# A change to a kernel

A Trainium2 kernel in Tile. Each change is traced through the code before it is run; then its result is given, and at the end why.

## The reference

~~~python
import jax, jax.numpy as jnp
from jax import lax
import numpy as np
D_MODEL = 1024
BATCH = 1
SEQ = 1024
DEPTH = 1
N_HEADS = 8
HEAD_DIM = 64
ATTN_WIDTH = N_HEADS * HEAD_DIM
IDX_HEADS = 8
IDX_DIM = 64
TOPK_MAX = 256
Q_BLOCK = 128
POOL_WINDOWS = (2, 4, 8, 16)
POOL_GROUPS = len(POOL_WINDOWS)
POOL_GROUP_DIM = 128
POOL_WIDTH = POOL_GROUPS * POOL_GROUP_DIM
D_FF = 2816
ROPE_THETA = 10000.0
EPS = 1e-6
SPLITS = (ATTN_WIDTH, HEAD_DIM, HEAD_DIM, IDX_HEADS * IDX_DIM, IDX_DIM, IDX_HEADS,
          POOL_WIDTH, D_MODEL, D_MODEL)
D_IN = sum(SPLITS)
SPLIT_POINTS = [int(c) for c in np.cumsum(SPLITS)[:-1]]
kernel_name = "hybrid_dsa_pool_macaron_block"
def rms_norm(x, g):
    xf = x.astype(jnp.float32)
    y = xf * lax.rsqrt(jnp.mean(xf * xf, axis=-1, keepdims=True) + EPS)
    return (y * g.astype(jnp.float32)).astype(x.dtype)
def rope_tables(positions, dim):
    inv_freq = ROPE_THETA ** (-jnp.arange(0, dim, 2, dtype=jnp.float32) / dim)
    ang = positions.astype(jnp.float32)[..., None] * inv_freq
    return jnp.cos(ang), jnp.sin(ang)
def apply_rope(x, cos, sin):
    xf = x.astype(jnp.float32)
    half = xf.shape[-1] // 2
    x1, x2 = xf[..., :half], xf[..., half:]
    return jnp.concatenate([x1 * cos - x2 * sin, x2 * cos + x1 * sin], axis=-1).astype(x.dtype)
def swiglu(h, w1, w3, w2):
    return (jax.nn.silu(h @ w1) * (h @ w3)) @ w2
def dsa_attention(q, k, v, qi, ki, wi, topk):
    B, S = q.shape[0], q.shape[1]
    n_blocks = S // Q_BLOCK
    scale = HEAD_DIM ** -0.5
    idx_scale = (IDX_DIM ** -0.5) * (IDX_HEADS ** -0.5)
    key_pos = jnp.arange(S)
    gather = jax.vmap(lambda t, i: t[i])
    def block(bi):
        start = bi * Q_BLOCK
        qb = lax.dynamic_slice_in_dim(q, start, Q_BLOCK, axis=1)
        qib = lax.dynamic_slice_in_dim(qi, start, Q_BLOCK, axis=1)
        wib = lax.dynamic_slice_in_dim(wi, start, Q_BLOCK, axis=1)
        qpos = start + jnp.arange(Q_BLOCK)
        causal = key_pos[None, :] <= qpos[:, None]
        dots = jnp.einsum('bqhd,bsd->bqhs', qib, ki).astype(jnp.float32)
        score = jnp.einsum('bqhs,bqh->bqs', jax.nn.relu(dots), wib.astype(jnp.float32)) * idx_scale
        score = jnp.where(causal[None], score, -jnp.inf)
        _, sel = lax.top_k(score, topk)
        valid = sel <= qpos[None, :, None]
        ks = gather(k, sel)
        vs = gather(v, sel)
        logits = jnp.einsum('bqhd,bqkd->bqhk', qb, ks).astype(jnp.float32) * scale
        logits = jnp.where(valid[:, :, None, :], logits, -jnp.inf)
        p = jax.nn.softmax(logits, axis=-1).astype(v.dtype)
        return jnp.einsum('bqhk,bqkd->bqhd', p, vs)
    out = lax.map(block, jnp.arange(n_blocks))
    return out.transpose(1, 0, 2, 3, 4).reshape(B, S, N_HEADS * HEAD_DIM)
def multiscale_pool(u, w, b, scale):
    B, S = u.shape[0], u.shape[1]
    ug = u.reshape(B, S, POOL_GROUPS, POOL_GROUP_DIM)
    count_base = jnp.arange(1, S + 1, dtype=jnp.float32)[None, :, None]
    outs = []
    for g, win in enumerate(POOL_WINDOWS):
        xg = ug[:, :, g].astype(jnp.float32)
        c = jnp.cumsum(xg, axis=1)
        lag = jnp.pad(c[:, :-win], ((0, 0), (win, 0), (0, 0)))
        mean = (c - lag) / jnp.minimum(count_base, float(win))
        outs.append(mean - xg)
    pooled = jnp.stack(outs, axis=2).astype(u.dtype)
    mixed = jnp.einsum('bsgc,gcd->bsgd', pooled, w) + b
    return mixed.reshape(B, S, POOL_WIDTH) * scale
def setup_inputs(seed: int = 0) -> dict:
    key = jax.random.key(seed)
    ks = jax.random.split(key, 24)
    L = DEPTH
    f32 = jnp.float32
    def nrm(k, shape, fan_in):
        return jax.random.normal(k, shape, f32) * (fan_in ** -0.5)
    def gain(k, shape):
        return 1.0 + 0.02 * jax.random.normal(k, shape, f32)
    return {
        "x": jax.random.normal(ks[0], (BATCH, SEQ, D_MODEL), f32),
        "positions": jnp.broadcast_to(jnp.arange(SEQ, dtype=jnp.int32), (BATCH, SEQ)),
        "ffn1_norm": gain(ks[1], (L, D_MODEL)),
        "ffn1_w1": nrm(ks[2], (L, D_MODEL, D_FF), D_MODEL),
        "ffn1_w3": nrm(ks[3], (L, D_MODEL, D_FF), D_MODEL),
        "ffn1_w2": nrm(ks[4], (L, D_FF, D_MODEL), D_FF),
        "mix_norm": gain(ks[5], (L, D_MODEL)),
        "w_in": nrm(ks[6], (L, D_MODEL, D_IN), D_MODEL),
        "q_norm": gain(ks[7], (L, HEAD_DIM)),
        "k_norm": gain(ks[8], (L, HEAD_DIM)),
        "pool_w": nrm(ks[9], (L, POOL_GROUPS, POOL_GROUP_DIM, POOL_GROUP_DIM), POOL_GROUP_DIM),
        "pool_b": 0.02 * jax.random.normal(ks[10], (L, POOL_GROUPS, POOL_GROUP_DIM), f32),
        "pool_scale": gain(ks[11], (L, POOL_WIDTH)),
        "proj_attn": nrm(ks[12], (L, ATTN_WIDTH, D_MODEL), ATTN_WIDTH),
        "proj_pool": nrm(ks[13], (L, POOL_WIDTH, D_MODEL), POOL_WIDTH),
        "w_out": nrm(ks[14], (L, D_MODEL, D_MODEL), D_MODEL),
        "ffn2_norm": gain(ks[15], (L, D_MODEL)),
        "ffn2_w1": nrm(ks[16], (L, D_MODEL, D_FF), D_MODEL),
        "ffn2_w3": nrm(ks[17], (L, D_MODEL, D_FF), D_MODEL),
        "ffn2_w2": nrm(ks[18], (L, D_FF, D_MODEL), D_FF),
    }
def reference(x, positions, ffn1_norm, ffn1_w1, ffn1_w3, ffn1_w2, mix_norm, w_in, q_norm, k_norm,
              pool_w, pool_b, pool_scale, proj_attn, proj_pool, w_out,
              ffn2_norm, ffn2_w1, ffn2_w3, ffn2_w2):
    B, S = x.shape[0], x.shape[1]
    topk = min(TOPK_MAX, S // 4)
    cos, sin = rope_tables(positions, HEAD_DIM)
    cos_h, sin_h = cos[:, :, None, :], sin[:, :, None, :]
    for l in range(DEPTH):
        x = x + 0.5 * swiglu(rms_norm(x, ffn1_norm[l]), ffn1_w1[l], ffn1_w3[l], ffn1_w2[l])
        h = rms_norm(x, mix_norm[l])
        z = h @ w_in[l]
        q, k, v, qi, ki, wi, u, g_attn, g_pool = jnp.split(z, SPLIT_POINTS, axis=-1)
        q = apply_rope(rms_norm(q.reshape(B, S, N_HEADS, HEAD_DIM), q_norm[l]), cos_h, sin_h)
        k = apply_rope(rms_norm(k, k_norm[l]), cos, sin)
        qi = apply_rope(qi.reshape(B, S, IDX_HEADS, IDX_DIM), cos_h, sin_h)
        ki = apply_rope(ki, cos, sin)
        y_attn = dsa_attention(q, k, v, qi, ki, wi, topk)
        y_pool = multiscale_pool(u, pool_w[l], pool_b[l], pool_scale[l])
        merged = (jax.nn.sigmoid(g_attn) * (y_attn @ proj_attn[l])
                  + jax.nn.sigmoid(g_pool) * (y_pool @ proj_pool[l]))
        x = x + merged @ w_out[l]
        x = x + 0.5 * swiglu(rms_norm(x, ffn2_norm[l]), ffn2_w1[l], ffn2_w3[l], ffn2_w2[l])
    return x
_drawn_inputs = setup_inputs
def setup_inputs(seed=0):
    import zlib
    import numpy as np
    out = dict(_drawn_inputs(seed))
    spreads = {}
    factors = {'ffn1_norm': 5.604,
     'mix_norm': 4.856,
     'q_norm': 8.0,
     'k_norm': 8.0,
     'pool_b': 5.43,
     'pool_scale': 6.535,
     'ffn2_norm': 7.906}
    for name, (base, spread) in spreads.items():
        noise = np.random.default_rng([zlib.crc32(name.encode()), seed]).standard_normal(out[name].shape)
        drawn = base * np.exp(spread * noise) if base else spread * noise
        out[name] = __import__('jax').numpy.asarray(drawn.astype(out[name].dtype))
    for name, factor in factors.items():
        out[name] = (out[name] * factor).astype(out[name].dtype)
    return out
~~~

## The kernel

This version passes the check below. Parts that the changes do not touch are left out, as marked.

~~~python
import concourse.bass as bass
import concourse.tile as tile
from concourse import mybir
from concourse.masks import make_identity
# ... lines 5 to 10 stand in the diff
S = 1024
D = 1024
FF = 2816
NB = S // 128
ND = D // 128
NF = FF // 128
NPAIR = NF // 2
H = 8
HD = 64
TOPK = 256
C_Q, C_K, C_V, C_QI, C_KI, C_WI, C_U, C_GA, C_GP = 0, 512, 576, 640, 1152, 1216, 1224, 1736, 2760
WINDOWS = (2, 4, 8, 16)
# ... lines 23 to 29 stand in the diff
            0.0749894231557846, 0.05623413249850273, 0.04216964915394783, 0.03162277489900589,
            0.023713737726211548, 0.017782794311642647, 0.013335213996469975, 0.009999999776482582,
# ... lines 32 to 38 left out
for _i in range(4):
    _sh = 127 - 12 * (_i + 1)
    _q = _rest >> _sh
    TWO_PI_PIECES.append(float(_q) * 2.0 ** (_lead - 12 * (_i + 1)))
    _rest -= _q << _sh
# ... lines 44 to 50 stand in the diff
        self.i, self.out = ins, out
        self.pe_t = self.dv_t = 0.0
        self.bg = None
# ... lines 54 to 66 left out
    def f(self, kib, *shape):
        return self.cut(self.fa, self.F_END, kib, shape)
    def r(self, kib, *shape):
        return self.cut(self.ra, self.R_END, kib, shape)
# ... lines 71 to 77 left out
        self.nc.tensor.matmul(out, rr(lhsT), rr(rhs), start=start, stop=stop)
        self.pe_t += max(108.0, rhs.free_size() * 0.4219)
    def tp(self, out, in_):
        self.nc.tensor.transpose(out, in_, self.ident)
        self.pe_t += 109.0
    def dve(self, n, fn, *a, **k):
        self.pump()
        self.dv_t = max(self.dv_t, self.pe_t) + 80.0 + 1.06 * n
        fn(*a, **k)
    def pump(self):
        while self.bg is not None and self.dv_t < self.pe_t:
            self.bg_step()
# ... lines 90 to 95 left out
    def split(self, hi, lo, src, lo_on="dve"):
        nc = self.nc
        nc.scalar.copy(rr(hi), src)
        if lo_on == "dve":
            self.dve(src.free_size(), nc.vector.tensor_tensor, rr(lo), src, hi, op=OP.subtract)
        else:
            nc.gpsimd.tensor_tensor(rr(lo), src, hi, op=OP.subtract)
    def rsqrt(self, y, v, t):
# ... lines 104 to 110 stand in the diff
            V.tensor_tensor(y, y, t, op=OP.mult)
        self.dv_t += 900
    def constants(self):
# ... lines 114 to 117 left out
        self.st = self.f(4.5, 128)
        self.cols = self.f(5.0, 128)
# ... lines 120 to 125 stand in the diff
        for j in range(16):
            nc.gpsimd.memset(self.cnt[:, j:j + 1], float(j + 1))
        nc.vector.reciprocal(self.cnt, self.cnt)
    def small_inputs(self):
# ... lines 130 to 133 left out
        nc.scalar.dma_start(pos.bitcast(I32)[0:8, :], self.i["positions"][0].rearrange("(b p) -> b p", p=128))
# ... lines 135 to 142 left out
    def rope_tables(self):
        nc = self.nc
        V = nc.vector
# ... lines 146 to 148 left out
        V.tensor_scalar(k, ang, 0.15915494309189535, ROUND, op0=OP.mult, op1=OP.add)
# ... lines 150 to 152 left out
        V.tensor_tensor(k, k, kh, op=OP.subtract)
        p = TWO_PI_PIECES
        for q, c in ((kh, p[0]), (kh, p[1]), (k, p[0]), (kh, p[2]), (k, p[1]), (kh, p[3]), (k, p[2]), (k, p[3])):
            V.scalar_tensor_tensor(ang, q, -c, ang, op0=OP.mult, op1=OP.add)
        V.tensor_scalar(ang, ang, 3.1415925, -3.1415925, op0=OP.min, op1=OP.max)
        V.scalar_tensor_tensor(k, ang, -1.0, ang, op0=OP.mult, op1=OP.max)
        V.tensor_scalar(k, k, -1.0, 1.5707963267948966, op0=OP.mult, op1=OP.add)
        A = nc.scalar
        A.activation(self.sin[:, :, 32:64], ang, AF.Sin)
# ... lines 162 to 180 stand in the diff
        tt = t.rearrange("p a (c n) -> p (a c) n", n=128)
        for c in range(ND):
            self.tp(tt[:, c], hnat[:, c * 128:(c + 1) * 128])
        hi, lo = (self.H[:, j, :, b * 128:(b + 1) * 128] for j in range(2))
        nc.scalar.copy(rr(hi), tt)
        self.dve(1024, nc.vector.tensor_tensor, rr(lo), tt, hi, op=OP.subtract)
    def gain_row(self, dst, src):
        self.nc.scalar.dma_start(dst, src.to_broadcast([128, D]))
    def wide(self, z, whi, wlo, src, n, cols=((0, 512), (512, 1024))):
        zf = z.rearrange("p a n -> p (a n)")
        for c in range(n):
            for j, (w, s) in enumerate(((whi, 0), (whi, 1), (wlo, 0))):
                for a, b in cols:
                    self.mm(zf[:, a:b], w[:, c], src(s, c)[:, a:b], start=(c == 0 and j == 0),
                            stop=(c == n - 1 and j == 2))
# ... lines 196 to 208 left out
    def ffn(self, w1, w3, w2, begin, start, hooks, last):
        nc = self.nc
        raw = [self.f(o, 8, 256) for o in (38, 46)]
        w2raw = self.f(54, 2, 1024)
        spl = [self.r(o, 2, 8, 128) for o in (64, 72, 80, 88)]
        w2s = [self.r(o, 2, 1024) for o in (96, 104)]
        at = [self.r(o, 2, 1024) for o in (112, 120, 128)]
# ... lines 216 to 237 left out
        def finish(f, z1, z3):
            a = at[f % 3]
            nc.scalar.activation(tmp, z1.rearrange("p a n -> p (a n)"), AF.Silu)
            self.dve(1024, nc.vector.tensor_tensor, tmp, z3.rearrange("p a n -> p (a n)"), tmp, op=OP.mult)
            self.split(a[:, 0], a[:, 1], tmp)
# ... lines 243 to 245 left out
        for p in range(NPAIR):
            for f in range(2):
                u = 4 * p + 2 * f
# ... lines 249 to 261 stand in the diff
                    load2(0)
                    split13(3)
                else:
                    self.wide(z1, spl[u % 4][:, 0], spl[u % 4][:, 1], self.h, ND)
                    split13(u + 3)
                    hooks(u)
                    self.wide(z3, spl[(u + 1) % 4][:, 0], spl[(u + 1) % 4][:, 1], self.h, ND)
                finish(2 * p + f, z1, z3)
# ... lines 270 to 280 left out
    def rope(self, out, x, n, b, t1, t2):
        P = self.nc.gpsimd
# ... lines 283 to 285 left out
        P.tensor_tensor(t1, x, c, op=OP.mult)
        P.tensor_tensor(t2[:, :, 0:32], x[:, :, 32:64], s0, op=OP.mult)
        P.tensor_tensor(t2[:, :, 32:64], x[:, :, 0:32], s1, op=OP.mult)
        P.tensor_tensor(out, t1, t2, op=OP.add)
    def narrow(self, b, parts, n, which=(0, 1)):
        t = self.ps()
        for c in range(ND):
            h = [self.H[:, s, c, b * 128:(b + 1) * 128] for s in range(2)]
            for j, (s, w) in enumerate(((0, 0), (0, 1), (1, 0))):
                for k in which:
                    self.mm(t[:, k, 0:n], h[s], parts[k][w](c), start=(c == 0 and j == 0), stop=(c == ND - 1 and j == 2))
        return t
    def ab_places(self):
        self.abraw = [self.fa[:, 38 * 256 + k * 2336:38 * 256 + (k + 1) * 2336].rearrange("p (c e) -> p c e", e=292)
# ... lines 300 to 302 left out
        b0 = self.ra[:, o + 3 * 2336:o + 3 * 2336 + 1168].rearrange("p (c e) -> p c e", e=292)
        b1 = self.r(120, 4, 292)
# ... lines 305 to 317 stand in the diff
        i, f, r = self.i, self.f, self.r
        winv = i["w_in"][0].rearrange("(c p) e -> p c e", p=128)
        flat = lambda t: t.rearrange("p a n -> p (a n)")
        zab = [f(26.5, 584), f(29, 584)]
# ... lines 322 to 326 left out
        Ss, o = {}, 6.0
        for b in range(2, NB):
# ... lines 329 to 341 stand in the diff
        def split_unit(u):
            if u < 20:
                k = u % 2
                s = ring[u % 3]
                self.split(s[:, 0], s[:, 1], raws[(u // 2) % 2][:, :, k * 128:(k + 1) * 128], "pool")
                if k == 1:
                    load_pair(u // 2 + 2)
        def unit(u):
            z = self.ps()
            s = ring[u % 3]
            self.wide(z, s[:, 0], s[:, 1], self.h, ND)
# ... lines 353 to 365 stand in the diff
            self.rope(rt1[:, 0:n], z3, n, b, rt1[:, 0:n], rt2[:, 0:n])
            if b >= 2:
                A.copy(rr(qn[:, 0:8, 0]), rt1[:, 0:8])
                self.dve(512, V.tensor_tensor, qn[:, 0:8, 1], rt1[:, 0:8], qn[:, 0:8, 0], op=OP.subtract)
            kk = rt1[:, n - 1:n].to_broadcast([128, 2, 64])
            A.copy(rr(qn[:, 8]), kk)
            self.dve(128, V.tensor_tensor, qn[:, 9], kk, qn[:, 8], op=OP.subtract)
        def idx_turn(b):
            if b >= 2:
                t = self.ps().rearrange("p a (c n) -> p (a c) n", n=128)
                for h in range(8):
                    self.tp(t[:, h], flat(qn[:, h]))
                A.copy(rr(qiS[b % 2]), t)
            t = self.ps()
            for j in range(2):
                self.tp(t[:, 0, j * 128:(j + 1) * 128], flat(qn[:, 8 + j]))
            A.copy(rr(kiS[:, :, b * 128:(b + 1) * 128]), t[:, 0, 0:256].rearrange("p (a n) -> p a n", a=2))
        def idx_scores(b):
            L = (b + 1) * 128
            sc = Ss[b]
            for h in range(8):
                t = self.ps()
                for j in range(2):
                    for n in range(0, L, 512):
                        w = min(512, L - n)
                        self.mm(t[:, n // 512, 0:w], qiS[b % 2][:, h], kiS[:, j, n:n + w], start=(j == 0), stop=(j == 1))
                rb = rbuf[h % 2][:, 0:L]
                A.activation(rb, flat(t)[:, 0:L], AF.Relu)
                w = self.wi[:, b * 8 + h:b * 8 + h + 1]
                if h == 0:
# ... lines 396 to 452 stand in the diff
                dst = pt[k % 2]
                P.tensor_tensor(dst[:, m:], src[:, m:], src[:, :S - m], op=OP.add)
                A.copy(dst[:, 0:m], src[:, 0:m])
                src, m, k = dst, 2 * m, k + 1
            dst = pt[k % 2]
            self.dve(w, V.tensor_tensor, src[:, 0:w], src[:, 0:w], self.cnt[:, 0:w], op=OP.mult)
# ... lines 459 to 468 stand in the diff
            self.split(ypool[g][:, 0], ypool[g][:, 1], y, "pool")
# ... lines 470 to 490 stand in the diff
            k = e % 2
            self.split(pp[:, 0], pp[:, 1], ppraw[:, :, k * 128:k * 128 + 128], "pool")
            if k == 1:
# ... lines 494 to 528 stand in the diff
            z = zcd[b % 2]
            y, t1, t2 = sets[b % 2]
            A.copy(z.rearrange("p (a n) -> p a n", a=2), t[:, :, 0:320])
            z3 = z[:, 0:576].rearrange("p (h d) -> p h d", d=64)
            A.activation(t1, z3, AF.Square)
            ss, yv, tv = (self.st[:, 72 + 9 * j:81 + 9 * j] for j in range(3))
            self.dve(576, V.tensor_reduce, ss, t1, op=OP.add, axis=AX.X)
            V.tensor_scalar(ss, ss, 1.0 / HD, EPS, op0=OP.mult, op1=OP.add)
            self.rsqrt(yv, ss, tv)
            self.dve(576, V.tensor_tensor, y, z3, yv.unsqueeze(2).to_broadcast([128, 9, 64]), op=OP.mult)
# ... lines 539 to 570 stand in the diff
            if e < 8:
# ... lines 572 to 579 stand in the diff
            A.copy(rr(qS[b % 2]), t)
        def logits(s):
            b, h = divmod(s, 8)
            L = (b + 1) * 128
# ... lines 584 to 587 left out
            for j in range(2):
                for n in range(0, L, 512):
                    w = min(512, L - n)
                    self.mm(t[:, n // 512, 0:w], qS[b % 2][:, h], kS[:, j, n:n + w], start=(j == 0), stop=(j == 1))
            p = lbuf[s % 4][:, 0:L]
# ... lines 593 to 602 stand in the diff
            b, h = divmod(s, 8)
            p = lbuf[s % 4]
            dst = pT[(s // 2) % 2]
            t = self.ps().rearrange("p a (c n) -> p (a c) n", n=128)
            for c in range(b + 1):
                self.tp(t[:, c], p[:, c * 128:(c + 1) * 128])
            hi, lo = (dst[:, j, 0:b + 1, h % 2] for j in range(2))
            A.copy(rr(hi), t[:, 0:b + 1])
            self.dve((b + 1) * 128, V.tensor_tensor, rr(lo), t[:, 0:b + 1], hi, op=OP.subtract)
        def mixv(s):
            b, h = divmod(s, 8)
            src = pT[(s // 2) % 2]
            o = self.ps()[:, 0, 0:256]
            for c in range(b + 1):
                for j in range(2):
                    self.mm(o, flat(vS[:, c]), flat(src[:, j, c]), start=(c == 0 and j == 0), stop=(c == b and j == 1))
            hp = h // 2
            for k in range(2):
                rows = slice(64 * k, 64 * k + 64)
                A.copy(ybot[rows], o[64:128, 128 * k:128 * k + 128])
                self.dve(128, V.tensor_tensor, ybuf[rows, hp], o[0:64, 128 * k:128 * k + 128], ybot[rows], op=OP.add)
# ... lines 624 to 635 stand in the diff
                mixv(s - 3)
            if s in (40, 44):
                split_pa((s - 40) // 4)
        self.bg = None
# ... lines 640 to 678 left out
    def run(self):
        tc, nc, i = self.tc, self.nc, self.i
        with tc.tile_pool(name="arena", bufs=1) as pool, \
                tc.tile_pool(name="acc", bufs=1, space=bass.MemoryType.PSUM) as pp, \
                tc.tile_pool(name="spill", bufs=1, space=bass.MemoryType.DRAM) as dr:
# ... lines 684 to 686 left out
            self.d_x = dr.tile([8, 128, 1024], F32, name="d_x")
            self.d_pool = dr.tile([8, 128, 1024], F32, name="d_pool")
            self.d_gate = dr.tile([8, 128, 1024], F32, name="d_gate")
            self.X = self.f(6, 8, 1024)
            self.H = self.r(0, 2, 8, 1024)
            xv = i["x"][0].rearrange("(b p) d -> b p d", p=128)
# ... lines 693 to 701 stand in the diff
                self.gain_row(gain, i["ffn1_norm"])
                load13(0, 0)
                for b in range(2, 4):
                    nc.sync.dma_start(self.X[:, b], xv[b])
                load13(0, 1)
# ... lines 707 to 740 stand in the diff
                load13(0, 1)
                self.gain_row(gain, i["ffn2_norm"])
                for b in range(NB):
# ... lines 744 to 757 stand in the diff
_INS = ["x", "positions", "ffn1_norm", "ffn1_w1", "ffn1_w3", "ffn1_w2", "mix_norm", "w_in", "q_norm", "k_norm",
        "pool_w", "pool_b", "pool_scale", "proj_attn", "proj_pool", "w_out", "ffn2_norm", "ffn2_w1", "ffn2_w3",
        "ffn2_w2"]
def kernel(**inputs):
    import numpy as _np
    import concourse.bacc as _bacc
    from concourse.bass_utils import run_bass_kernel_spmd as _run
# ... lines 765 to 775 left out
~~~

## The check

Each version is built for the chip and then run in the instruction-level simulator with its race detector on. The run must end, and the outputs must be finite and agree with the reference within bounds. A version can fail by a data race, a semaphore race, a deadlock, NaN or inf, wrong values, a read of memory that it has not written, or a refusal by the build. The simulator fills memory that was never written with NaN and refuses most reads of bytes that still belong to an earlier tile. Tile gives a tile its slot at its first write; tiles of one tag take their slots in the order in which the code first writes them, while other ready work may be reordered; a deadlock over slots is found when the kernel is built.

## Change 1, to the kernel above

~~~diff
--- before.py
+++ after.py
@@ -5,6 +5,7 @@
 F32 = mybir.dt.float32
 F32R = mybir.dt.float32r
 I32 = mybir.dt.int32
+F16 = mybir.dt.float16
 AF = mybir.ActivationFunctionType
 OP = mybir.AluOpType
 AX = mybir.AxisListType
@@ -23,7 +24,6 @@
 EPS = 1e-6
 IDX_SCALE = (64.0 ** -0.5) * (8.0 ** -0.5)
 BIG = 1e30
-TAKEN = -3e38
 ROUND = 12582912.0
 INV_FREQ = [1.0, 0.7498942017555237, 0.5623413324356079, 0.4216965138912201, 0.3162277638912201,
             0.23713737726211548, 0.17782793939113617, 0.1333521455526352, 0.10000000149011612,
@@ -44,7 +44,7 @@
 def rr(ap):
     return ap.bitcast(F32R)
 class Block:
-    F_END = 70
+    F_END = 71
     R_END = 136
     def __init__(self, tc, ins, out):
         self.tc, self.nc = tc, tc.nc
@@ -104,7 +104,7 @@
         V = self.nc.vector
         V.tensor_scalar(t.bitcast(I32), v.bitcast(I32), 1, None, op0=OP.logical_shift_right)
         V.tensor_scalar(y.bitcast(I32), t.bitcast(I32), -1.0, float(0x5F3759DF), op0=OP.mult, op1=OP.add)
-        for _ in range(4):
+        for _ in range(3):
             V.tensor_tensor(t, y, y, op=OP.mult)
             V.tensor_tensor(t, t, v, op=OP.mult)
             V.tensor_scalar(t, t, -0.5, 1.5, op0=OP.mult, op1=OP.add)
@@ -120,6 +120,7 @@
         self.inv = self.f(5.5, 32)
         self.cnt = self.f(5.625, 16)
         self.wi = self.f(5.6875, 64)
+        self.state = self.f(70, 256)
         make_identity(nc, self.ident)
         for j, v in enumerate(INV_FREQ):
             nc.gpsimd.memset(self.inv[:, j:j + 1], v)
@@ -162,19 +163,24 @@
         A.activation(self.cos[:, :, 0:32], k, AF.Sin)
         A.copy(self.cos[:, :, 32:64], self.cos[:, :, 0:32])
         A.mul(self.sin[:, :, 0:32], self.sin[:, :, 32:64], -1.0)
-    def norm_front(self, b, gain, hnat):
+    def norm_square(self, b, hnat):
+        self.nc.scalar.activation(hnat, self.X[:, b], AF.Square, accum_out=self.st[:, b:b + 1])
+    def norm_stats(self, b, n):
+        ss, y, t = (self.st[:, 8 * j + b:8 * j + b + n] for j in range(3))
+        self.dve(0, self.nc.vector.tensor_scalar, ss, ss, 1.0 / D, EPS, op0=OP.mult, op1=OP.add)
+        self.rsqrt(y, ss, t)
+    def norm_scale(self, b, gain, hnat, both=True):
         nc = self.nc
-        x = self.X[:, b]
-        o = 4 * b
-        ss, y, t = (self.st[:, o + j:o + j + 1] for j in range(3))
-        nc.scalar.activation(hnat, x, AF.Square, accum_out=ss)
-        self.dve(0, nc.vector.tensor_scalar, ss, ss, 1.0 / D, EPS, op0=OP.mult, op1=OP.add)
-        self.rsqrt(y, ss, t)
-        if b % 2:
+        x, y = self.X[:, b], self.st[:, 8 + b:9 + b]
+        if both and b % 2:
             nc.scalar.activation(hnat, x, AF.Copy, scale=y)
             nc.gpsimd.tensor_tensor(hnat, hnat, gain, op=OP.mult)
         else:
             self.dve(1024, nc.vector.scalar_tensor_tensor, hnat, x, y, gain, op0=OP.mult, op1=OP.mult)
+    def norm_front(self, b, gain, hnat):
+        self.norm_square(b, hnat)
+        self.norm_stats(b, 1)
+        self.norm_scale(b, gain, hnat)
     def norm_back(self, b, hnat):
         nc = self.nc
         t = self.ps()
@@ -249,13 +255,17 @@
                 z1, z3 = self.ps(), self.ps()
                 if u == 0:
                     self.open = ((self.nps - 1) % 4, (self.nps - 2) % 4)
+                    def quarter(z, k, q):
+                        self.wide(z, spl[k][:, 0], spl[k][:, 1], self.h, ND, ((q * 256, q * 256 + 256),))
                     for q in range(4):
                         start(q)
-                        cols = ((q * 256, q * 256 + 256),)
-                        self.wide(z1, spl[0][:, 0], spl[0][:, 1], self.h, ND, cols)
+                        quarter(z1, 0, q)
                         if q == 0:
                             split13(1)
-                        self.wide(z3, spl[1][:, 0], spl[1][:, 1], self.h, ND, cols)
+                        if q == 1:
+                            quarter(z3, 1, 0)
+                        if q >= 1:
+                            quarter(z3, 1, q)
                         if q == 2:
                             split13(2)
                     self.open = ()
@@ -305,13 +315,17 @@
         self.ab_tiles = (t, b0, b1)
         whole = lambda x: lambda c: x[:, c]
         self.ab = [[whole(t[0]), whole(t[1])], [whole(t[2]), lambda c: b0[:, c] if c < 4 else b1[:, c - 4]]]
-    def ab_split(self):
+    def ab_split(self, step):
         t, b0, b1 = self.ab_tiles
-        nc = self.nc
-        self.split(t[0], t[1], self.abraw[0], "pool")
-        nc.scalar.copy(rr(t[2]), self.abraw[1])
-        nc.gpsimd.tensor_tensor(rr(b0), self.abraw[1][:, 0:4], t[2][:, 0:4], op=OP.subtract)
-        nc.gpsimd.tensor_tensor(rr(b1), self.abraw[1][:, 4:8], t[2][:, 4:8], op=OP.subtract)
+        nc, raw = self.nc, self.abraw
+        if step == 0:
+            nc.scalar.copy(rr(t[0]), raw[0])
+        elif step == 1:
+            nc.gpsimd.tensor_tensor(rr(t[1]), raw[0], t[0], op=OP.subtract)
+        else:
+            nc.scalar.copy(rr(t[2]), raw[1])
+            nc.gpsimd.tensor_tensor(rr(b0), raw[1][:, 0:4], t[2][:, 0:4], op=OP.subtract)
+            nc.gpsimd.tensor_tensor(rr(b1), raw[1][:, 4:8], t[2][:, 4:8], op=OP.subtract)
     def mix(self, nback):
         nc = self.nc
         A, V, P = nc.scalar, nc.vector, nc.gpsimd
@@ -329,13 +343,13 @@
             Ss[b] = f(o, (b + 1) * 128)
             o += 0.5 * (b + 1)
         Wk = f(22.5, 1024)
-        m8 = self.st[:, 64:72]
         tri = f(37, 256)
-        pwraw = f(34, 4, 128)
+        pwraw = f(34.5, 4, 128)
         raws = [f(38, 8, 256), f(46, 8, 256)]
         ring = [r(o, 2, 8, 128) for o in (112, 64, 72)]
-        cols20 = [C_U + 128 * g for g in range(4)] + [C_GP + 128 * e for e in range(8)] + \
-                 [C_GA + 128 * e for e in range(8)]
+        tile_of = lambda c, a, n: [c + 128 * e for e in range(a, a + n)]
+        cols20 = tile_of(C_U, 0, 2) + tile_of(C_GA, 0, 2) + tile_of(C_U, 2, 2) + tile_of(C_GA, 2, 2) + \
+            tile_of(C_GP, 0, 8) + tile_of(C_GA, 4, 4)
         def load_pair(j):
             if j < 10:
                 nc.sync.dma_start(raws[j % 2], winv[:, :, cols20[2 * j]:cols20[2 * j] + 256])
@@ -353,13 +367,15 @@
             return flat(z)
         def idx_cols(b):
             return self.narrow(b, self.ab, 292, which=(0, 1) if b >= 2 else (1,))
-        def idx_front(b, t):
+        def idx_take(b, t):
             z = zab[b % 2]
             if b >= 2:
                 A.copy(z.rearrange("p (a n) -> p a n", a=2), t[:, :, 0:292])
                 A.activation(self.wi[:, b * 8:b * 8 + 8], z[:, 576:584], AF.Copy, scale=IDX_SCALE)
             else:
                 A.copy(z[:, 292:584], t[:, 1, 0:292])
+        def idx_front(b):
+            z = zab[b % 2]
             h0 = 0 if b >= 2 else 8
             n = 9 - h0
             z3 = z[:, h0 * 64:576].rearrange("p (h d) -> p h d", d=64)
@@ -396,57 +412,98 @@
                     self.dve(L, V.tensor_scalar, sc, rb, w, None, op0=OP.mult)
                 else:
                     self.dve(L, V.scalar_tensor_tensor, sc, rb, w, sc, op0=OP.mult, op1=OP.add)
-            self.dve(128, V.tensor_tensor, sc[:, b * 128:L], sc[:, b * 128:L], tri[:, 128:256], op=OP.add)
+            self.dve(128, V.tensor_tensor, sc[:, b * 128:L], sc[:, b * 128:L], tri[:, 128:256], op=OP.subtract)
         done = set()
+        junk = [Wk[:, 0:512].bitcast(F16), Wk[:, 512:1024].bitcast(F16)]
+        groups = ((7, 6, 2), (5, 4, 3))
+        st = self.state
+        def cells(j, g):
+            return st[:, 6 * j + 3 * g:6 * j + 3 * g + 3]
         def topk():
+            key, flip, cand, cnt, acc, val, up = (lambda g, j=j: cells(j, g) for j in range(7))
+            c0 = st[:, 48:51]
+            cost = lambda b: 80 + 1.1 * 128 * (b + 1)
+            one = lambda t, k: t[:, k:k + 1]
+            n_of = lambda b: (b + 1) * 128
+            def count(g, thr, op):
+                for k, b in enumerate(groups[g]):
+                    V.tensor_scalar(junk[0][:, 0:n_of(b)], Ss[b], one(thr, k) if thr is not None else 0.0, None, op0=op,
+                                    op1=OP.add, accum_out=one(cnt(g), k))
+                    yield cost(b)
+            for g in range(2):
+                for k, b in enumerate(groups[g]):
+                    V.memset(one(c0, k), 2.0 * TOPK - 0.5 - n_of(groups[0][k]))
+                V.memset(key(g).bitcast(I32), 0)
+                yield from count(g, None, OP.is_ge)
+                V.tensor_scalar(acc(g).bitcast(I32), cnt(g), TOPK - 0.5, None, op0=OP.is_lt)
+                V.tensor_scalar(flip(g).bitcast(I32), acc(g).bitcast(I32), 31, 31, op0=OP.logical_shift_left,
+                                op1=OP.arith_shift_right)
+            V.tensor_scalar(up(0).bitcast(I32), flip(0).bitcast(I32), -2147483648, None, op0=OP.bitwise_xor)
+            yield 600
+            def take(g, bit):
+                if g == 0:
+                    V.tensor_tensor(acc(g).bitcast(I32), cnt(g), c0, op=OP.is_ge)
+                else:
+                    V.tensor_scalar(acc(g).bitcast(I32), cnt(g), TOPK - 0.5, None, op0=OP.is_ge)
+                V.tensor_scalar(acc(g).bitcast(I32), acc(g).bitcast(I32), bit, None, op0=OP.logical_shift_left)
+                V.tensor_tensor(key(g).bitcast(I32), key(g).bitcast(I32), acc(g).bitcast(I32), op=OP.bitwise_or)
+            def candidate(g, bit):
+                V.tensor_scalar(cand(g).bitcast(I32), key(g).bitcast(I32), 1 << bit, None, op0=OP.bitwise_or)
+                V.tensor_tensor(cand(g).bitcast(I32), cand(g).bitcast(I32), (up(0) if g == 0 else flip(1)).bitcast(I32),
+                                op=OP.bitwise_xor)
+            for bit in range(30, -2, -1):
+                if bit < 30:
+                    take(0, bit + 1)
+                if bit < 0:
+                    break
+                candidate(0, bit)
+                for k, b in enumerate(groups[0]):
+                    A.activation(junk[1][:, 0:n_of(b)], Ss[b], AF.Sign, bias=one(cand(0), k), accum_out=one(cnt(0), k))
+                candidate(1, bit)
+                yield 400
+                yield from count(1, cand(1), OP.is_ge)
+                take(1, bit)
+                yield 200
+            for g in range(2):
+                V.tensor_tensor(val(g).bitcast(I32), key(g).bitcast(I32), flip(g).bitcast(I32), op=OP.bitwise_xor)
+            yield from count(0, val(0), OP.is_gt)
+            V.scalar_tensor_tensor(up(0), val(0), -1.0, val(0), op0=OP.mult, op1=OP.max)
+            V.scalar_tensor_tensor(up(0), up(0), 1.2 * 2.0 ** -24, val(0), op0=OP.mult, op1=OP.add)
+            V.tensor_scalar(acc(0).bitcast(I32), cnt(0), TOPK - 0.5, None, op0=OP.is_ge)
+            V.copy_predicated(val(0), acc(0).bitcast(I32), up(0))
+            yield 300
+            for g in (0, 1):
+                yield from count(g, val(g), OP.is_gt)
+                V.tensor_scalar(cnt(g), cnt(g), -1.0, float(TOPK), op0=OP.mult, op1=OP.add)
             for b in range(2, NB):
-                L = (b + 1) * 128
-                sc, wk = Ss[b], Wk[:, 0:L]
-                for k in range(TOPK // 8):
-                    src = sc if k == 0 else wk
-                    V.max(m8, src)
-                    yield 80 + 1.06 * L
-                    V.match_replace(out=wk, in_to_replace=m8, in_values=src, imm_value=TAKEN)
-                    yield 80 + 1.06 * L
-                V.tensor_tensor(sc, wk, sc, op=OP.is_equal)
-                yield 80 + 1.06 * L
-                V.tensor_scalar(sc, sc, -BIG, None, op0=OP.mult)
+                g = 0 if b in groups[0] else 1
+                k = groups[g].index(b)
+                n = n_of(b)
+                sc, eq, cum = Ss[b], junk[0][:, 0:n], junk[1][:, 0:n]
+                v = one(val(g), k)
+                V.tensor_scalar(eq, sc, v, None, op0=OP.is_equal)
+                yield cost(b)
+                V.tensor_tensor_scan(cum, eq, eq, 0.0, op0=OP.add, op1=OP.bypass)
+                yield cost(b)
+                V.scalar_tensor_tensor(cum, cum, one(cnt(g), k), eq, op0=OP.is_gt, op1=OP.mult)
+                yield cost(b)
+                V.scalar_tensor_tensor(sc, sc, v, cum, op0=OP.is_lt, op1=OP.max)
+                A.mul(sc, sc, BIG)
                 done.add(b)
-                yield 80 + 0.6 * L
-        load_pair(0)
-        nc.sync.dma_start(pwraw, i["pool_w"][0].rearrange("g c d -> c g d"))
-        for b in range(NB):
-            nback(b)
-            t = idx_cols(b)
-            if b >= 1:
-                idx_turn(b - 1)
-            idx_front(b, t)
-            if b == 1:
-                P.memset(tri, 0.0)
-                P.affine_select(tri[:, 128:256], tri[:, 128:256], pattern=[[-1, 128]], compare_op=OP.is_ge,
-                                fill=-BIG, base=0, channel_multiplier=1)
-            if b >= 3:
-                idx_scores(b - 1)
-            if b == 6:
-                split_unit(0)
-                load_pair(1)
-        idx_turn(NB - 1)
-        split_unit(1)
-        idx_scores(NB - 1)
-        self.bg = topk()
+                yield cost(b)
         u32 = [f(54, 1024), f(58, 1024)]
         pt = [f(62, 1024), f(66, 1024)]
-        pooled = r(80, 2, 1024)
+        pooled = [r(80, 2, 1024), r(120, 2, 1024)]
         pws = r(128, 2, 4, 128)
         ypool = [r(o, 2, 1024) for o in (88, 96, 104, 120)]
-        ppraw = f(26.5, 4, 256)
+        ppraw = f(58, 4, 256)
         pps = [r(132, 2, 4, 128), r(128, 2, 4, 128)]
         ppv = i["proj_pool"][0].rearrange("(c p) e -> p c e", p=128)
+        sg = f(54, 1024)
         stage = pt
-        self.split(pws[:, 0], pws[:, 1], pwraw, "pool")
-        def window(g, z):
+        early = [f(26.5, 1024), f(30.5, 1024)]
+        def window(g):
             u = u32[g % 2]
-            A.copy(u, z)
             w = WINDOWS[g]
             m, k, src = 1, 0, u
             while m < w:
@@ -459,10 +516,10 @@
             self.dve(1024, V.scalar_tensor_tensor, dst[:, w:], src[:, w:], 1.0 / w, u[:, w:], op0=OP.mult,
                      op1=OP.subtract)
             self.dve(w, V.tensor_tensor, dst[:, 0:w], src[:, 0:w], u[:, 0:w], op=OP.subtract)
-            self.split(pooled[:, 0], pooled[:, 1], dst, "pool")
+            self.split(pooled[g % 2][:, 0], pooled[g % 2][:, 1], dst, "pool")
         def pool_out(g):
             z = self.ps()
-            self.wide(z, pws[:, 0, g:g + 1], pws[:, 1, g:g + 1], lambda s, c: pooled[:, s], 1)
+            self.wide(z, pws[:, 0, g:g + 1], pws[:, 1, g:g + 1], lambda s, c: pooled[g % 2][:, s], 1)
             y = u32[g % 2]
             self.dve(1024, V.tensor_scalar, y, flat(z), self.pool_b[:, g:g + 1], self.pool_s[:, g:g + 1], op0=OP.add,
                      op1=OP.mult)
@@ -470,21 +527,62 @@
         def load_pp(j):
             if j < 4:
                 nc.sync.dma_start(ppraw, ppv[:, :, j * 256:(j + 1) * 256])
+        def gate_out(e, z, buf):
+            A.activation(buf, z, AF.Sigmoid)
+            nc.scalar.dma_start(self.d_gate[e], buf)
+            self.pump()
+        nc.sync.dma_start(pwraw, i["pool_w"][0].rearrange("g c d -> c g d"))
+        for b in range(NB):
+            t = idx_cols(b)
+            idx_take(b, t)
+            nback(b)
+            if b == 2:
+                load_pair(0)
+            if b >= 4:
+                idx_scores(b - 2)
+            if b >= 1:
+                idx_turn(b - 1)
+            idx_front(b)
+            if b == 1:
+                P.memset(tri, 0.0)
+                P.affine_select(tri[:, 128:256], tri[:, 128:256], pattern=[[-1, 128]], compare_op=OP.is_ge,
+                                fill=BIG, base=0, channel_multiplier=1)
+            if b == 6:
+                split_unit(0)
+                load_pair(1)
+        split_unit(1)
+        idx_scores(NB - 2)
+        idx_turn(NB - 1)
+        A.copy(u32[0], unit(0))
+        split_unit(2)
+        idx_scores(NB - 1)
+        self.split(pws[:, 0], pws[:, 1], pwraw, "pool")
+        window(0)
+        self.bg = topk()
+        def next_unit(u):
+            z = unit(u)
+            split_unit(u + 2)
+            return z
+        A.copy(u32[1], next_unit(1))
+        window(1)
+        gate_out(0, next_unit(2), early[0])
+        gate_out(1, next_unit(3), early[1])
+        pool_out(0)
+        A.copy(u32[0], next_unit(4))
+        window(2)
+        pool_out(1)
+        A.copy(u32[1], next_unit(5))
+        window(3)
+        gate_out(2, next_unit(6), early[0])
+        pool_out(2)
+        gate_out(3, next_unit(7), early[1])
+        pool_out(3)
         load_pp(0)
-        for g in range(4):
-            z = unit(g)
-            split_unit(g + 2)
-            if g > 0:
-                pool_out(g - 1)
-            window(g, z)
+        rawCD = [f(26.5, 8, 320), f(38, 8, 320)]
+        cd = [[r(80, 8, 320), r(90, 8, 320)], [r(100, 8, 320), r(120, 8, 320)]]
         held = None
         for e in range(8):
-            z = unit(4 + e)
-            split_unit(6 + e)
-            if e == 0:
-                pool_out(3)
-            s = u32[e % 2]
-            A.activation(s, z, AF.Sigmoid)
+            A.activation(sg, next_unit(8 + e), AF.Sigmoid)
             if held is not None:
                 nc.scalar.dma_start(self.d_pool[held], stage[held % 2])
             pp = pps[e % 2]
@@ -494,35 +592,29 @@
                 load_pp(e // 2 + 1)
             z2 = self.ps()
             self.wide(z2, pp[:, 0], pp[:, 1], lambda s, c: ypool[c][:, s], 4)
-            self.dve(1024, V.tensor_tensor, stage[e % 2], flat(z2), s, op=OP.mult)
+            self.dve(1024, V.tensor_tensor, stage[e % 2], flat(z2), sg, op=OP.mult)
             held = e
-        rawCD = [f(26.5, 8, 320), f(52, 8, 320)]
-        cd = [[r(80, 8, 320), r(90, 8, 320)], [r(100, 8, 320), r(120, 8, 320)]]
-        for e in range(8):
-            z = unit(12 + e)
-            split_unit(14 + e)
-            A.activation(stage[e % 2], z, AF.Sigmoid) if e > 0 else None
-            if e == 0:
+            if e == 4:
+                nc.sync.dma_start(rawCD[0], winv[:, :, 0:320])
+        for e in range(4, 8):
+            z = next_unit(12 + e)
+            if e == 4:
                 nc.scalar.dma_start(self.d_pool[held], stage[held % 2])
-                A.activation(stage[0], z, AF.Sigmoid)
-                nc.sync.dma_start(rawCD[0], winv[:, :, 0:320])
-            nc.scalar.dma_start(self.d_gate[e], stage[e % 2])
-            if e == 3:
                 self.split(cd[0][0], cd[0][1], rawCD[0], "pool")
+            gate_out(e, z, stage[e % 2])
             if e == 5:
                 nc.sync.dma_start(rawCD[1], winv[:, :, 320:640])
             if e == 6:
                 self.split(cd[1][0], cd[1][1], rawCD[1], "pool")
-            self.pump()
         cdp = [[(lambda x: lambda c: x[:, c])(x) for x in p] for p in cd]
         qnat = f(38, 8, 8, 64)
         kS = r(64, 2, 1024)
         vS = r(72, 8, 2, 64)
         zcd = [f(54, 640), f(56.5, 640)]
         sets = [tuple(f(59.25 + 2.25 * j, 9, 64) for j in range(3)), tuple(f(26.5 + 2.25 * j, 9, 64) for j in range(3))]
-        khl = f(66, 2, 2, 64)
-        gq = f(67, 64)
-        gk = f(67.25, 64)
+        khl = [f(68, 2, 2, 64), f(69, 2, 2, 64)]
+        gq = f(67.25, 64)
+        gk = f(67.5, 64)
         nc.sync.dma_start(gq, i["q_norm"].to_broadcast([128, 64]))
         nc.sync.dma_start(gk, i["k_norm"].to_broadcast([128, 64]))
         def qkv_front(b, t):
@@ -539,32 +631,32 @@
             self.dve(512, V.tensor_tensor, y[:, 0:8], y[:, 0:8], gq.unsqueeze(1).to_broadcast([128, 8, 64]), op=OP.mult)
             self.dve(64, V.tensor_tensor, y[:, 8], y[:, 8], gk, op=OP.mult)
             self.rope(t1, y, 9, b, t1, t2)
-            A.copy(qnat[:, b], t1[:, 0:8])
+            A.mul(qnat[:, b], t1[:, 0:8], -0.125)
             kk = t1[:, 8:9].to_broadcast([128, 2, 64])
-            A.copy(rr(khl[:, 0]), kk)
-            P.tensor_tensor(khl[:, 1], kk, khl[:, 0], op=OP.subtract)
+            kb = khl[b % 2]
+            A.copy(rr(kb[:, 0]), kk)
+            P.tensor_tensor(kb[:, 1], kk, kb[:, 0], op=OP.subtract)
             self.split(vS[:, b, 0], vS[:, b, 1], z[:, 576:640], "pool")
         def qkv_turn(b):
             t = self.ps()
             for j in range(2):
-                self.tp(t[:, 0, j * 128:(j + 1) * 128], flat(khl[:, j]))
+                self.tp(t[:, 0, j * 128:(j + 1) * 128], flat(khl[b % 2][:, j]))
             A.copy(rr(kS[:, :, b * 128:(b + 1) * 128]), t[:, 0, 0:256].rearrange("p (a n) -> p a n", a=2))
         for b in range(NB):
             t = self.narrow(b, cdp, 320)
-            if b > 0:
-                qkv_turn(b - 1)
+            if b > 1:
+                qkv_turn(b - 2)
             qkv_front(b, t)
             self.pump()
-        qkv_turn(NB - 1)
         yT = r(0, 2, 4, 1024)
         pT = [r(32, 2, 8, 2, 128), r(48, 2, 8, 2, 128)]
-        lbuf = [f(54 + 4 * j, 1024) for j in range(4)]
+        lbuf = [f(o, 1024) for o in (58, 62, 54, 66)]
         qS = [r(76, 8, 128), r(80, 8, 128)]
-        qhl = f(26.5, 8, 2, 64)
+        qhl = f(33, 8, 2, 64)
         ybuf = f(30.5, 4, 128)
         ybot = f(32.5, 128)
         pav = i["proj_attn"][0].rearrange("(c p) e -> p c e", p=128)
-        paraw = [f(33, 4, 256), f(62, 4, 256), f(66, 4, 256), f(62, 4, 256)]
+        paraw = [f(26.5, 4, 256), f(62, 4, 256), f(66, 4, 256), f(62, 4, 256)]
         pas = [r(o, 2, 4, 128) for o in (84, 88, 92)]
         nc.sync.dma_start(paraw[0], pav[:, :, 0:256])
         def split_pa(e):
@@ -572,8 +664,9 @@
                 p = pas[e % 3]
                 k = e % 2
                 self.split(p[:, 0], p[:, 1], paraw[e // 2][:, :, k * 128:k * 128 + 128], "pool")
+        def q_split(b):
+            self.split(qhl[:, :, 0], qhl[:, :, 1], qnat[:, b], "pool")
         def q_turn(b):
-            self.split(qhl[:, :, 0], qhl[:, :, 1], qnat[:, b], "pool")
             t = self.ps().rearrange("p a (c n) -> p (a c) n", n=128)
             for h in range(8):
                 self.tp(t[:, h], flat(qhl[:, h]))
@@ -593,10 +686,9 @@
             o = 100 + 4 * (s % 4)
             mx, sm = self.st[:, o:o + 1], self.st[:, o + 1:o + 2]
             bias = Ss[b] if b >= 2 else tri[:, 128 * (1 - b):256]
-            self.dve(L, V.tensor_tensor_reduce, out=p, in0=flat(t)[:, 0:L], in1=bias, op0=OP.add, op1=OP.max, scale=1.0,
-                     scalar=-3e38, accum_out=mx)
-            V.tensor_scalar(mx, mx, -0.125, None, op0=OP.mult)
-            A.activation(p, p, AF.Exp, bias=mx, scale=0.125, accum_out=sm)
+            self.dve(L, V.tensor_tensor_reduce, out=p, in0=flat(t)[:, 0:L], in1=bias, op0=OP.add, op1=OP.min, scale=1.0,
+                     scalar=3e38, accum_out=mx)
+            A.activation(p, p, AF.Exp, bias=mx, scale=-1.0, accum_out=sm)
             V.reciprocal(sm, sm)
             P.tensor_scalar(p, p, sm, 1.0, op0=OP.mult, op1=OP.mult)
         def turn(s):
@@ -624,12 +716,19 @@
             if hp == 3:
                 self.split(yT[:, 0, :, b * 128:(b + 1) * 128], yT[:, 1, :, b * 128:(b + 1) * 128], ybuf, "pool")
         steps = NB * H
+        q_split(0)
         q_turn(0)
+        qkv_turn(NB - 2)
         for s in range(steps + 4):
             if s < steps:
-                if s % 8 == 4 and s // 8 + 1 < NB:
-                    q_turn(s // 8 + 1)
+                if s // 8 + 1 < NB:
+                    if s % 8 == 0:
+                        q_split(s // 8 + 1)
+                    if s % 8 == 4:
+                        q_turn(s // 8 + 1)
                 logits(s)
+            if s == 2:
+                qkv_turn(NB - 1)
             if 2 <= s < steps + 2:
                 turn(s - 2)
             if s >= 4 and s % 2 == 0:
@@ -693,9 +792,41 @@
             ov = self.out[0].rearrange("(b p) d -> b p d", p=128)
             winv = i["w_in"][0].rearrange("(c p) e -> p c e", p=128)
             gain = self.f(66, 1024)
-            hn = [self.f(54, 1024), self.f(58, 1024)]
-            hm = [self.f(56.25, 1024), self.f(62, 1024)]
+            hn = [self.f(o, 1024) for o in (54, 58, 62)]
+            hm = [self.f(o, 1024) for o in (38, 42, 62)]
             self.ab_places()
+            def pair(b, h):
+                self.norm_square(b, h[b % 3])
+                self.norm_square(b + 1, h[b % 3])
+                self.norm_stats(b, 2)
+                self.norm_scale(b, gain, h[b % 3])
+            def odd(b, h):
+                self.norm_scale(b, gain, h[b % 3])
+            def back(b, h):
+                self.norm_back(b, h[b % 3])
+            def after_sum(b, h):
+                if b == 1:
+                    pair(0, h)
+                    odd(1, h)
+                if b == 3:
+                    pair(2, h)
+                if b == 4:
+                    back(0, h)
+                    back(1, h)
+                    odd(3, h)
+                if b == 5:
+                    pair(4, h)
+                if b == 6:
+                    back(2, h)
+                    back(3, h)
+                    odd(5, h)
+                if b == 7:
+                    pair(6, h)
+            def after_all(k, h):
+                back(2 * k, h)
+                back(2 * k + 1, h)
+                if k == 2:
+                    odd(7, h)
             def begin1(load13, split13):
                 for b in range(2):
                     nc.sync.dma_start(self.X[:, b], xv[b])
@@ -707,34 +838,42 @@
                 for b in range(4, 8):
                     nc.sync.dma_start(self.X[:, b], xv[b])
                 self.constants()
-                self.norm_front(0, gain, hn[0])
-                self.norm_front(1, gain, hn[1])
+                pair(0, hn)
+                odd(1, hn)
                 split13(0)
+                pair(2, hn)
             def start1(q):
-                for b in (2 * q, 2 * q + 1):
-                    self.norm_back(b, hn[b % 2])
-                    if b + 2 < NB:
-                        self.norm_front(b + 2, gain, hn[b % 2])
+                back(2 * q, hn)
+                back(2 * q + 1, hn)
+                if q < 3:
+                    odd(2 * q + 3, hn)
+                if q < 2:
+                    pair(2 * q + 4, hn)
             def hooks1(u, *a):
                 if u == 2:
                     self.small_inputs()
                 if u == 4:
                     self.rope_tables()
+                if u == 4 * NPAIR - 4:
+                    nc.sync.dma_start(self.abraw[0], winv[:, :, 640:932])
+                if u == 4 * NPAIR - 3:
+                    self.ab_split(0)
                 if u == "down" and a[0] == NPAIR - 1:
-                    nc.sync.dma_start(self.abraw[0], winv[:, :, 640:932])
                     nc.sync.dma_start(self.abraw[1], winv[:, :, 932:1224])
                     self.gain_row(gain, i["mix_norm"])
+                if u == 4 * NPAIR - 2:
+                    self.ab_split(1)
+                if u == 4 * NPAIR - 1:
+                    self.ab_split(2)
             def last1(b):
-                if b == 0:
-                    self.ab_split()
-                self.norm_front(b, gain, hm[b % 2])
-                nc.scalar.dma_start(self.d_x[b], self.X[:, b])
-                if b >= 1:
-                    self.norm_back(b - 1, hm[(b - 1) % 2])
+                after_sum(b, hm)
+                if b % 2:
+                    for k in (b - 1, b):
+                        nc.scalar.dma_start(self.d_x[k], self.X[:, k])
             self.ffn(i["ffn1_w1"][0], i["ffn1_w3"][0], i["ffn1_w2"][0], begin1, start1, hooks1, last1)
             def nback(b):
-                if b == 1:
-                    self.norm_back(7, hm[1])
+                if b in (0, 2):
+                    after_all(2 + b // 2, hm)
             last_down = self.mix(nback)
             def begin2(load13, split13):
                 load13(0, 0)
@@ -744,14 +883,10 @@
                     last_down(b)
                     if b == 0:
                         split13(0)
-                    self.norm_front(b, gain, hn[b % 2])
-                    if 1 <= b < 6:
-                        self.norm_back(b - 1, hn[(b - 1) % 2])
-                    if b >= 6:
-                        self.norm_back(b - 1, hn[(b - 1) % 2])
+                    after_sum(b, hn)
             def start2(q):
-                if q == 1:
-                    self.norm_back(7, hn[1])
+                if q in (1, 3):
+                    after_all(2 + q // 2, hn)
             def last2(b):
                 nc.sync.dma_start(ov[b], self.X[:, b])
             self.ffn(i["ffn2_w1"][0], i["ffn2_w3"][0], i["ffn2_w2"][0], begin2, start2, lambda *a: None, last2)
~~~

### Trace

1. The hunks in diff order.
 - Constants: `F16` added, `TAKEN` removed, `F_END` 70 to 71, `state` at f(70, 256).
 - `rsqrt` runs three refinement rounds, not four.
 - `norm_front` is cut into square, stats and scale, with `st` columns 8*j+b.
 - The `ffn` opening delays the z3 quarters. `ab_split` runs in three steps.
 - In `mix`, `pwraw` moves from f(34) to f(34.5), `cols20` is reordered, `idx_front` is divided, and `topk` becomes a bitwise search.
 - The pool and gate order, `early`, `ppraw`, `sg`, `khl`, `lbuf`, `qhl` and `paraw` move. Logits are negated.
 - `run`: `hn` and `hm` have three buffers each, with new `pair`, `odd`, `back`, `after_sum` and `after_all`.

2. Space. The two arenas were 70+136 KiB and are now 71+136 = 207 KiB, or 211,968 bytes per partition. The Trainium skill's SBUF page gives about 208 KiB usable, 212,992 bytes. `state` spans 70 to 71, and its last column used is 50 of 256. The sum fits.

3. FFN opening. z1 gets quarters 0,1,2,3 at q=0..3. z3 gets quarters 0 and 1 at q=1, 2 at q=2, 3 at q=3. `split13(1)` comes at q=0, ahead of its first read at q=1. Each 256-column group finishes before the next `start` in its bank, so a cleared flag hurts no open sum. Closed.

4. Three-buffer rotation in `begin1`/`start1`. pair(0) writes hn[0], odd(1) hn[1], pair(2) hn[2]. start1(0): back 0 and 1, odd(3) to hn[0], pair(4) to hn[1]. start1(1): back 2 and 3, odd(5) to hn[2], pair(6) to hn[0]. start1(2): back 4 and 5, odd(7) to hn[1]. start1(3): back 6 and 7. Each buffer is turned before it is rewritten. hn[2] is 62..66 and `gain` starts at 66. `st` columns are 0..23, clear of 72..115. Closed.

5. `ab_split` steps. `abraw[0]` is 38..47.125 KiB, over `raw`. At u=40 the load follows `split13(43)`, the last split, so `raw` is spent. The calls for u=41 and u=43 and the offset `o` stand in left-out lines; nothing is concluded from them. hm[0] and hm[1] at 38..46 are first written in `last1(1)`, after the splits.

6. Rotation in `last1` and `mix`. after_sum(1): pair(0), odd(1). (3): pair(2). (4): back 0 and 1, odd(3). (5): pair(4). (6): back 2 and 3, odd(5). (7): pair(6). What is left for `mix`? back 4 to 7, and `odd(7)`. `after_all(2, hm)` runs in `nback(0)` and contains `if k == 2: odd(7, h)`. So `norm_scale(7)` is issued inside `mix`, where it reads `self.X[:, 7]`. Previously all eight `norm_front` calls were made in `last1`, and only `norm_back(7)`, which reads `hm`, was left to `mix`.

7. Does X[7] survive until then? `self.X = self.f(6, 8, 1024)` covers 6..38 KiB, each block 4 KiB; X[7] is 34..38. What does `mix` write before `nback(0)`? `load_pair(0)` is now at b==2, after hm's last turn, so 38..46 is safe. idx_take(0) writes zab[0] at 26.5..28.78, in X[5], whose `odd(5)` ran in after_sum(6). Those two close.

8. The remaining early write is `nc.sync.dma_start(pwraw, i["pool_w"][0]...)`, which stands directly before `for b in range(NB)`. `pwraw = f(34.5, 4, 128)` has 512 floats, 2 KiB: 34.5..36.5 KiB. That is columns 128..639 of X[7]. In program order the DMA comes first; then idx_cols(0), idx_take(0), nback(0), and within it odd(7).

9. Could ordering save the old bytes? Tile tracks overlapping accesses in program order. The DMA waits for earlier readers of X[7] (the square in pair(6) and the spill to `d_x[7]`). `odd(7)` comes after and gets a read-after-write wait on the DMA. So `nc.scalar.activation(hnat, x, AF.Copy, scale=y)` reads pool_w in 512 of its 1024 columns on every schedule. No race: both accesses are ordered, in the wrong order. The bytes were written and are finite, and they lie inside one arena tile, so no unwritten-memory report arises from them.

10. Effect. The statistic y for block 7 came from the true X, but half of the scaled row is pool_w (spread about 0.09) times y and gain instead of x, which is of order one or more. `back(7)` puts this into H[..., 896:1024]. q, k, v, index, pool and gate columns of tokens 896..1023 all come from it. The residual is intact because `d_x[7]` was spilled first, but the merged branch for 128 of 1024 tokens is computed from a broken h, and the second FFN then reads the changed sum. That is gross error, not rounding.

11. Remaining places, briefly.
 - `topk`: group 0 counts by Sign sums, and 2*256-0.5-n is the matching cut; `up` holds the sign-reversed flip, so the bias is minus the candidate. The masked entries are -1e30, finite. Counts fit F16 junk, since `accum_out` is a separate fp32 column. Equal values are ranked by the scan, at most 1024, exact in F16.
 - Logits: q times -0.125, mask +BIG, `min`, then exp(mx - p): consistent signs, and `Ss` ends at +BIG for dropped keys.
 - `khl[1]` at 69..70 is turned at s=2, before lbuf[3] (66..70) is written at s=3. lbuf[2] at s=2 is 54..58.
 - `qhl` 33..37 stops at `tri` 37. `ppraw` 58..62 loads after pool_out(3), u32[1]'s last use.
 - The two `pooled` buffers: [0] is rewritten in window(2), after pool_out(0). ypool[3] at 120..128 shares pooled[1], but in pool_out(3) the split follows the matmuls that read it.
 None of these gives a fault.

12. Forecast. No illegal operand was found in the printed lines, though the integer immediates in `topk` are not settled by the Trainium skill. The `pwraw` load over X[7] before `odd(7)` is certain on every schedule, ordered and finite, so the run should end and the comparison should miss in the last 128 tokens.

Verdict before the run: it gives wrong values (chance of passing: 5 in 100).

### Result

The version gave wrong values.

~~~text
output 0 (1, 1024, 1024): relative error 2.988e-01 (under 2e-2 is asked for); farthest at (0, 972, 206): -55.751243591308594 for 78.12907409667969
~~~

## Trying a fix

Steps 6 to 10 found it: the relative error 2.988e-01, farthest at token 972, fits block 7 (tokens 896 to 1023), normalised after `pwraw` overwrote `X[7]`. The load must follow `odd(7)`; beside `load_pair(0)` it does, and the overlap of `norm_scale` stays.

~~~diff
--- before.py
+++ after.py
@@ -532,5 +532,4 @@
             nc.scalar.dma_start(self.d_gate[e], buf)
             self.pump()
-        nc.sync.dma_start(pwraw, i["pool_w"][0].rearrange("g c d -> c g d"))
         for b in range(NB):
             t = idx_cols(b)
@@ -538,4 +537,5 @@
             nback(b)
             if b == 2:
+                nc.sync.dma_start(pwraw, i["pool_w"][0].rearrange("g c d -> c g d"))
                 load_pair(0)
             if b >= 4:
~~~

`nback(0)` issues `odd(7)` two iterations before the moved load, so Tile makes the load wait for that read of `X[7]`. Its reader, the split into `pws`, still comes after the loop. No address changes: 34.5 to 36.5 KiB stays clear of `zab` and `tri`. What remains is a buffer in the left-out lines that might share 36 to 36.5 KiB, or a second fault in `topk` hidden by the first; both seem unlikely. Chance of passing: 88 in 100.

The patched version passed the check.

The pass confirms that the load, placed after `odd(7)`, leaves the values in bounds, and it shows no second fault in `topk` or elsewhere within the check; the patched version was not run on a chip. The patch cures the fault and keeps the rest of the change. It gives up only the load's head start over the first passes of the loop. The earliest place by the code is right after `nback(0)`.

## Why change 1 failed

The deciding rule is Tile's: accesses to shared bytes of one tile, at least one of them a write, keep the order in which the code writes them. It removes the race and preserves the wrong order.

In the first kernel the same early load was harmless: `last1` called `norm_front` for all eight blocks before `mix` began. By the code a chip would be harmed too, since the order written is itself wrong; not run there.

The trace in hindsight. The forecast before the run was right. Steps 8 and 9 decided it, and the spans and columns they give hold when recounted. Step 5 says itself that the hook calls for u=41 and u=43 are left out. Step 9's "inside one arena tile" rests on left-out allocation lines; the result, finite wrong values and no read refusal, fits it. The pass of the patched version settles, for the check only, the integer immediates in `topk` doubted in step 12 and the places closed in step 11.

To carry over. When a change moves a read of a buffer from one phase into a later one, list every load or write in the later phase that reuses those bytes and check that it stands after the moved read in program order, since Tile orders the two as written.
